# One hybrid transformer layer with modulation, two attention paths and gated MLP

A Trainium2 kernel in Tile, and a series of changes to it. Each change is traced through the code, then its result is given.

The kernel normalises and modulates 512 tokens, runs two attention paths and an output projection, and finishes with a gated convolutional MLP, using matmuls on high and low parts of each operand. In the MLP, `up_post` turns each up-projection bank into a `y` tile and queues the splitting of the gated values in `work`, which `step(3)` drains three items at a time in list order. The down-projection forms seven block products over three `phase` calls and a closing loop, accumulating in the banks `bR`, `bW`, `bS` and `bV`; `park` sends some stationary operands to `pk34` and `pk22` in HBM, and `load_s34` and `load_a22` bring them back. Weight forms come from the generator `forms`, a few ahead of the product that uses them. Tiles take slots from tagged pools (`t2` has nine, `raw` two, `g` thirty-five), and tracked dependencies generate every semaphore between vector, scalar, tensor engine and DMA queues.

## The inputs

The reference program's inputs, by name, type and shape:

~~~text
x: float32 [1, 512, 1024]
c: float32 [1, 1024]
positions: int32 [1, 512]
w_ada: float32 [1, 1024, 6144]
b_ada: float32 [1, 6144]
norm1_g: float32 [1, 1024]
w_in: float32 [1, 1024, 3352]
lb_logits: float32 [2, 512]
hg_norm_g: float32 [1, 128]
q_norm_g: float32 [1, 64]
k_norm_g: float32 [1, 3, 64]
pe_cmp: float32 [1, 2, 32, 64]
w_cmp1: float32 [1, 2, 2048, 256]
w_cmp2: float32 [1, 2, 256, 64]
w_out: float32 [1, 1024, 1024]
norm2_g: float32 [1, 1024]
w_up: float32 [1, 1024, 5632]
conv_w: float32 [1, 3, 5632]
conv_b: float32 [1, 5632]
w_down: float32 [1, 2816, 1024]
~~~

## The kernel

This version passes the check below. Parts that the changes do not touch are left out, as marked.

~~~python
from contextlib import ExitStack
import numpy as np
import concourse.bass as bass
import concourse.tile as tile
from concourse import mybir
from concourse._compat import with_exitstack
F32 = mybir.dt.float32
F32R = mybir.dt.float32r
BF16 = mybir.dt.bfloat16
I32 = mybir.dt.int32
U8 = mybir.dt.uint8
AF = mybir.ActivationFunctionType
ALU = mybir.AluOpType
AX = mybir.AxisListType
PSUM = bass.MemoryType.PSUM
P = 128
T = 512
NT = T // P
D = 1024
KT = D // P
FF = 2816
NFF = FF // P
EPS = 1e-6
NEG = -1e30
HD = 64
NCMP = 31
WARM = 8
WARM2 = 8
WARM3 = 8
NJ = NFF // 2
NQ = NJ // 2 + 1
ORDERS = [[(q, e) for q in range(NQ - 2) for e in es] + [(q, e) for e in (0, 1) for q in (NQ - 2, NQ - 1)]
          for es in ((0, 1), (1, 0))]
SCRATCH = 1024
LAG = 4
PREP = ('sq2 sq3 rq2 rq3', '', 'nq0', 'fq0', 'nq1', '', 'lq0', 'fq1', 'nq2', '', 'lq1', 'fq2', 'nq3', 'lq2', 'fq3',
        'lq3', 'sk0 rk0 sk1 rk1', 'nk0 fk0 sk2 rk2', 'nk1 fk1 sk3 rk3', 'lk0 nk2 fk2', 'lk1 nk3 fk3 sa0 ra0',
        'sa1 ra1 lk2 na0 fa0', 'sa2 ra2 lk3 na1 fa1', 'sa3 ra3 la0 na2 fa2', '', 'la1 na3 fa3', '', 'la2', '', 'la3',
        '', '')
ROWS = (0, 1, 2, 3, 5)
QUICK = (0, 7)
FLV = ((0, 0), (2, 0), (3, 0))
FIRST = ("X X X X A Q A F Q A x0 x1 x2 x3 x0 x1 V x0 x1 f00 f01 f10 f11 x2 f00 f00 f01 f01 f10 f10",
         "f11 f11 x3 x2 f20 s0 x3 s0 s0 f20 f30 f30 c0 f21 f31 w0 h0 h0 w0 h0 f20 f30 f21 f21 f31 f31 Z Z q0 Z",
         "s1 s1 q0 s1 g0 T Q g0 F c1 w1 Z w1 h1 h1 A q0 Q e0 e0 s2 s2 q1 s2 c2 q1 g1 g1 w2 M",
         "h2 e1 w3 w2 q1 h2 T w3 A q1 e2 s4 s3 F s3 e1 s3 q2 c3 q2 s4 e2 h3 s4 q2 g2 q2 Q s4 A",
         "h3 q3 Q s4 e3 q3 s4 g2 A s4 q3 s4 c4 T w4 e3 w4 h4 Q F s5 s5 A q3 s5 h4 c5 s6 q4 T",
         "w5 h5 Q w6 e4 q4 s6 q4 s6 w5 g3 s6 s6 I h5 s6 s6 s6 e4 g3 q4 q5 q5 s7 c6 e5 s7 q5 q5 h6",
         "w6 s7 w7 s7 e5 h6 s7 q6 s7 s7 s7 e6 w7 q6 c7 h7 q6 T q6 B h7 h7 e6 e7 T T q7 T G T",
         "T q7 q7 e7 q7 T",)
EPOS = 1
VLAG = 1
ADL = 1
ADAS = (3, 4, 2)
ADW = 1024
ORDER = ("ppdsdddpsdddpdpspdpdpppppddpdsdpppdddpdsdpsdddpdpdpdddpddddpppdadaappaadldappasdddadadppapddaadlsada",
# ... lines 57 to 59 left out
LEVELS = (1, 2, 4, 8, 16, 32, 64)
C_IDENT = 0
C_INV = 128
C_LMASK = 136
C_CMASK = C_LMASK + sum(P // n for n in LEVELS)
C_CAUS = C_CMASK + NT * 32
C_BLK = C_CAUS + P
C_ANY = C_BLK + 4
C_DIAG = C_ANY + NT
C_COLS = C_DIAG + P // 4
ROPE_INV = [1.0, 0.1939227432012558, 0.03760603070259094, 0.007292664609849453,
# ... lines 71 to 92 left out
def hybrid_layer_kernel(ctx: ExitStack, tc: tile.TileContext, d: dict, out: bass.AP, dbg=None):
    nc = tc.nc
    ve, sc, gp, pe, sp = nc.vector, nc.scalar, nc.gpsimd, nc.tensor, nc.sync
    cst = ctx.enter_context(tc.tile_pool(name="cst", bufs=1))
    gran = ctx.enter_context(tc.tile_pool(name="gran", bufs=35))
    wp = ctx.enter_context(tc.tile_pool(name="wp", bufs=2))
    tp = ctx.enter_context(tc.tile_pool(name="tp", bufs=2))
    sm = ctx.enter_context(tc.tile_pool(name="sm", bufs=4))
    psum = ctx.enter_context(tc.tile_pool(name="psum", bufs=8, space=PSUM))
    hbm = ctx.enter_context(tc.tile_pool(name="hbm", bufs=1, space=bass.MemoryType.DRAM))
    ctx.enter_context(tc.manual_schedule())
    uid = [0]
    def nm(s):
        uid[0] += 1
        return f"{s}_{uid[0]}"
    def G(shape, dt=F32, s="g"):
        return gran.tile([P] + list(shape), dt, tag="g", name=nm(s))
    def PS(s="ps"):
        return psum.tile([P, 512], F32, tag="b", name=nm(s))
    def TMP(shape, dt=F32, tag="tmp"):
        n = 1
        for a in shape[1:]:
            n *= a
        if n > 256:
            return tp.tile(shape, dt, tag="t2", name=nm(tag), bufs=9)
        return tp.tile(shape, dt, tag="t1", name=nm(tag), bufs=4)
    def SM(shape, tag, dt=F32):
        return sm.tile(shape, dt, tag=tag, name=nm(tag))
    def f32(ap):
        return ap.bitcast(F32)
    def split(hi, lo, src, eng=None):
        sc.copy(hi, src)
        (eng or ve).tensor_tensor(lo, src, f32(hi), ALU.subtract)
    def mm3(o, ah, al, bh, bl, start, stop):
        pe.matmul(o, ah, bh, start=start, stop=False, skip_group_check=True)
        pe.matmul(o, ah, bl, start=False, stop=False, skip_group_check=True)
        pe.matmul(o, al, bh, start=False, stop=stop, skip_group_check=True)
    def dump(name, ap):
        if dbg is not None:
            o = nc.dram_tensor("dbg_" + name, ap.shape, F32, kind="ExternalOutput").ap()
            sp.dma_start(o, f32(ap))
            dbg.append(name)
    def chain(*gens):
        for g in gens:
            yield from g
    x_view = d["x"].rearrange("b (i p) c -> p (b i) c", p=P)
# ... lines 139 to 141 left out
    wu_view = d["w_up"].rearrange("b (k p) c -> p (b k) c", p=P)
    wd_view = d["w_down"].rearrange("b (k p) c -> p (b k) c", p=P)
    w1_view = d["w_cmp1"].rearrange("b v (m p) c -> p (b v) m c", p=P)
    out_view = out.rearrange("b (i p) c -> p (b i) c", p=P)
    def load(name, shape, *pieces):
        return name, shape, pieces
    def cols256(name, view, col, k0=0, nk=KT):
        return load(name, [nk, 256], (slice(None), view[:, k0:k0 + nk, col:col + 256]))
    loads = [load("q0", [4, 512], (slice(None), win_view[:, 0:4, 2048:2560])),
             load("q4", [4, 512], (slice(None), win_view[:, 4:8, 2048:2560])),
             *[load(f"kv{k0}", [4, 512], (slice(None), win_view[:, k0:k0 + 4, 2816:3328])) for k0 in (0, 4)]]
    for k0 in (0, 4):
        loads.append(load(f"a{k0}", [4, 280], ((slice(None), slice(None), slice(0, 256)),
                                               win_view[:, k0:k0 + 4, 2560:2816]),
                          ((slice(None), slice(None), slice(256, 280)), win_view[:, k0:k0 + 4, 3328:3352])))
    loads += [cols256("hq0", win_view, 0), cols256("hf1", win_view, 768), cols256("hq1", win_view, 256)]
    hv_view = win_view[:, :, 1024:1536].rearrange("p k (h j e) -> p k h j e", h=2, j=2)
    for p in range(2):
        loads += [load(f"w1{m}", [2, 4, 256], *[((slice(None), b), w1_view[:, b, 4 * m:4 * m + 4, :])
                                                for b in range(2)]) for m in (2 * p, 2 * p + 1)]
        loads.append(load(f"hv{'eo'[p]}", [KT, 256], *[((slice(None), slice(None), slice(P * h, P * h + P)),
                                                      hv_view[:, :, h, p]) for h in range(2)]))
    loads += [cols256(f"hg{p}", win_view, 1536 + 256 * p) for p in range(2)]
    for c in range(2):
        loads += [load(f"{n}{c}", [4, 512], (slice(None), wo_view[:, k0:k0 + 4, 512 * c:512 * c + 512]))
                  for n, k0 in (("on", 4), ("oh", 0))]
    for f in range(NFF):
        loads.append(load(f"up{f}", [2, KT, P], *[((slice(None), s), wu_view[:, :, s * FF + f * P:s * FF + (f + 1) * P])
                                                  for s in range(2)]))
    for a in range(2):
        loads += [load(f"d{'ab'[a]}{q}", [min(2, NJ - 2 * q), D],
                       (slice(None), wd_view[:, 4 * q + a:min(4 * q + a + 3, NFF):2])) for q in range(NQ)]
    for q in range(NQ):
        loads += [load(f"d{n}{q}", [min(2, NJ - 2 * q), 512],
                       (slice(None), wd_view[:, 4 * q + a:min(4 * q + a + 3, NFF):2, 512:D])) for a, n in ((0, "x"), (1, "y"))]
    issued = []
    def issue():
        if len(issued) < len(loads):
            name, shape, pieces = loads[len(issued)]
            if name[0] == "d" and shape[0] * shape[1] <= 1024:
                raw = G(shape, s="rawd")
            else:
                raw = wp.tile([P] + shape, F32, tag="raw", name=nm("raw"))
            for sl, src in pieces:
                sp.dma_start(raw[sl], src)
            issued.append(raw)
    taken = [0]
    def take(name):
        i = taken[0]
        assert loads[i][0] == name, (loads[i][0], name)
        while len(issued) < min(i + (5 if loads[min(len(issued), len(loads) - 1)][0][0:2] in ("dx", "dy") else 2), len(loads)):
            issue()
        taken[0] += 1
        return issued[i]
    def parts(raw, eng=None, g=False):
        if g:
            hi, lo = (G(list(raw.shape)[1:], F32R, s="wg") for _ in range(2))
        else:
            hi = wp.tile(list(raw.shape), F32R, tag="whi", name=nm("whi"))
            lo = wp.tile(list(raw.shape), F32R, tag="wlo", name=nm("wlo"))
        split(hi, lo, raw, eng)
        return hi, lo
    made = [0]
    def form(src):
        made[0] += 1
        if made[0] % 3 != 2:
            return parts(src)
        t = wp.tile([P, 2] + list(src.shape)[1:], F32R, tag="aw", name=nm("w3"), bufs=1)
        split(t[:, 0], t[:, 1], src)
        return t[:, 0], t[:, 1]
    ahead = []
    def piece(g=False):
        name, _, _ = loads[taken[0] - 1] if ahead_raw else loads[taken[0]]
        if not ahead_raw:
            raw = take(name)
            if name.startswith(("hq", "hf", "hg", "hvo")):
                ahead_raw.extend(raw[:, :, j * P:(j + 1) * P] for j in range(2))
            elif name.startswith("up"):
                ahead_raw.extend(raw[:, s] for s in range(2))
            elif raw.shape[1] == 4 and raw.shape[2] == 256:
                ahead_raw.append(raw)
            else:
                n = raw.shape[1] // 2 if raw.shape[2] == 256 else 2
                ahead_raw.extend(raw[:, a:a + n] for a in range(0, raw.shape[1], n))
        raw = ahead_raw.pop(0)
        ahead.append(form(raw) if name.startswith("up") else parts(raw, None, g))
    ahead_raw = []
    def next_parts(more=True, g=False):
        if not ahead:
            piece(g)
        w = ahead.pop(0)
        if more:
            piece()
        return w
    crow = cst.tile([8, P], F32, name="crow")
    sp.dma_start(crow, d["c"].rearrange("b (k p) -> (b k) p", p=P))
    cb = cst.tile([P, C_COLS], F32, name="cb")
# ... lines 239 to 242 left out
    vrow = cst.tile([72, P], F32, name="vrow")
# ... lines 244 to 249 left out
    def load_ada():
        k = len(ada)
        r = []
        for half in range(2):
            t = G([4, 2, P], s="ada")
            for e in range(2):
                sp.dma_start(t[:, :, e], ada_first[:, 4 * half:4 * half + 4, e, k * P:(k + 1) * P])
            r.append(t)
        ada.append(r)
    xs = []
    def load_x():
        xs.append(G([D], s="x"))
        sp.dma_start(xs[-1], x_view[:, len(xs) - 1])
    raw_f = []
    raw_q = []
    def load_q():
        k = len(raw_q)
        if k % 4 == 0:
            issued.append(wp.tile([P, 4, 512], F32, tag="raw", name=nm("raw")))
        sp.dma_start(issued[k // 4][:, k % 4], win_view[:, k, 2048:2560])
        raw_q.append(issued[k // 4][:, k % 4])
    def load_f():
        k = len(raw_f)
        if k % 2 == 0:
            gf[0] = G([4, 256], s="rawf")
        raw_f.append(gf[0][:, k % 2 * 2:k % 2 * 2 + 2])
        sp.dma_start(raw_f[-1], win_view[:, 2 * k:2 * k + 2, 512:768])
    gf = [None]
    taken[0] = 2
    posi = cst.tile([P, NT], I32, name="posi")
    gains = cst.tile([P, 4, HD], F32, name="gains")
    hgg = cst.tile([P, 1], F32, name="hgg")
    def load_small():
        sp.dma_start(posi, d["positions"].rearrange("b (i p) -> p (b i)", p=P))
        sp.dma_start(gains[:, 0], d["q_norm_g"][0].partition_broadcast(P))
        sp.dma_start(gains[:, 1:4], d["k_norm_g"][0].partition_broadcast(P))
        sp.dma_start(hgg, d["hg_norm_g"].rearrange("b e -> e b"))
    ones = cst.tile([P, P], F32, name="ones")
# ... lines 288 to 291 left out
    for _ in range(WARM):
        pe.matmul(warm, wrm[:, 0:P], wrm, start=True, stop=True)
    mhalf = cst.tile([P, 16], F32, name="mhalf")
    ve.memset(mhalf, -0.5)
    vps = PS()
    pe.transpose(vps[:, 0:8], crow, ident[0:8, 0:8])
    csig = cst.tile([P, 8], F32, name="csig")
    sc.activation(csig, vps[:, 0:8], AF.Tanh, scale=0.5)
    cs = cst.tile([P, 8], F32, name="cs")
    ve.scalar_tensor_tensor(cs, csig, 1.0, vps[:, 0:8], ALU.add, ALU.mult)
    ve.tensor_scalar(cs, cs, 0.5, None, ALU.mult)
    cs32 = cst.tile([P, KT, 32], F32, name="cs32")
    ve.tensor_copy(cs32, cs.unsqueeze(2).to_broadcast([P, KT, 32]))
    sel = cst.tile([P, 1], F32, name="sel")
# ... lines 306 to 308 left out
    for _ in range(WARM2):
        pe.matmul(warm, wrm[:, 0:P], wrm, start=True, stop=True)
    pe.transpose(vps[:, 8:80], vrow, ident[0:72, 0:72])
    for _ in range(WARM3):
        pe.matmul(warm, wrm[:, 0:P], wrm, start=True, stop=True)
    vt = cst.tile([P, 72], F32, name="vt")
    bsc1 = cst.tile([P, 8], F32, name="bsc1")
    ss1 = cst.tile([P, NT], F32, name="ss1")
    rs1 = cst.tile([P, NT], F32, name="rs1")
    def rstd(o, s, scale, eps):
        n = s.shape[-1]
        ve.tensor_scalar(o, s, scale, eps, ALU.mult, ALU.add)
        gp.tensor_tensor(o, o, mhalf[:, 0:n], ALU.pow)
    xnT = [G([2, T], s="xnT") for _ in range(4)]
    def xn_flip(i, half):
        ps = PS()
        for k in range(4):
            kk = half * 4 + k
            pe.transpose(ps[:, k * P:(k + 1) * P], xs[i][:, kk * P:(kk + 1) * P], ident)
        return ps.rearrange("p (e k t) -> p e k t", e=2, k=2)
    def xn_out(i, half, copy, ps, es=(0, 1)):
        for e in es:
            copy(xnT[2 * half + e][:, :, i * P:(i + 1) * P], ps[:, e])
    sa1 = cst.tile([P, 2, 8], F32, name="sa1")
    sh1, a1 = sa1[:, 0], sa1[:, 1]
    hT = []
    def ada_first_row(k):
        c0 = k % 2 * 256
        for half in range(2):
            for j in range(4):
                g = 32 * j
                pe.matmul(rows[g:g + 32, c0:c0 + 256], cs32[:, 4 * half + j],
                          ada[k][half][:, j].rearrange("p e c -> p (e c)"),
                          start=(half == 0), stop=(half == 1), skip_group_check=True)
            yield
        t = TMP([P, 2, P], tag="row")
# ... lines 345 to 358 left out
    def ada_col(k):
        t, one = arow.pop(k)
        ps = adcs[0][:, k % 2 * 256:k % 2 * 256 + 256]
        for e in range(2):
            if one is sel:
                pe.transpose(ps[:, e * P:e * P + P], t[:, e], ident)
            else:
                pe.matmul(ps[:, e:e + 1], t[:, e], one, start=True, stop=True)
        if one is not sel:
            return ps
        ve.tensor_reduce(sa1[:, :, k], ps.rearrange("p (e g c) -> p e g c", e=2, g=4)[:, :, :, 0], AX.X, ALU.add)
        return sa1[:, :, k]
    def h_scale(k, adc):
        ve.tensor_tensor(sh1[:, k:k + 1], adc[:, 0:1], vt[:, k:k + 1], ALU.add)
        ve.scalar_tensor_tensor(a1[:, k:k + 1], adc[:, 1:2], bsc1[:, k:k + 1], vt[:, 48 + k:49 + k],
                                ALU.add, ALU.mult)
    def h_tile(k):
        h = G([2, T], F32R, s="hT")
        xk = xnT[k // 2][:, k % 2]
        for sl in (slice(0, 256), slice(256, 512)) if k == 0 else (slice(0, 512),):
            sc.activation(h[:, 0, sl] if k in QUICK else xk[:, sl], xk[:, sl], AF.Identity, bias=sh1[:, k:k + 1],
                          scale=a1[:, k:k + 1])
        if k not in QUICK:
            sc.copy(h[:, 0], xk)
        yield
# ... lines 384 to 391 left out
    identr = cst.tile([P, P], F32R, name="identr")
    onesr = cst.tile([P, P], F32R, name="onesr")
    bsc2 = cst.tile([P, 8], F32, name="bsc2")
    lbv = cst.tile([P, 4], F32, name="lbv")
    fc1 = cst.tile([P, 4], F32, name="fc1")
    fc2 = cst.tile([P, 4], F32, name="fc2")
    fc2n = cst.tile([P, 4], F32, name="fc2n")
    def gate_tables():
        sc.copy(identr, ident)
        sc.copy(onesr, ones)
        ve.tensor_scalar(bsc2, vt[:, 32:40], 1.0, None, ALU.add)
        ve.tensor_tensor(lbv, vt[:, 64:68], vt[:, 68:72], ALU.subtract)
        sc.activation(lbv, lbv, AF.Tanh, scale=0.5)
        ve.tensor_scalar(fc1, lbv, 0.25, 0.75, ALU.mult, ALU.add)
        ve.tensor_scalar(fc2, lbv, -0.25, 0.25, ALU.mult, ALU.add)
        ve.tensor_scalar(fc2n, fc2, -1.0, None, ALU.mult)
    sn = cst.tile([P, NT, 8], F32, name="sn")
    co = cst.tile([P, NT, 8], F32, name="co")
    ctab = G([NT, 4, HD], s="ctab")
    stab = cst.tile([P, NT, 4, 16], F32, name="stab")
    ang = cst.tile([P, NT, 8], F32, name="ang")
    def all_tables():
# ... lines 414 to 417 left out
        posf = cst.tile([P, NT], F32, name="posf")
# ... lines 419 to 421 left out
        rnd = cst.tile([P, NT, 8], F32, name="rnd")
        MAGIC = 12582912.0
# ... lines 424 to 460 left out
    def first_weights(k):
        wq[k] = G([2, 512], F32R, s="wq")
        sc.copy(wq[k][:, 0], raw_q[k])
        yield
        ve.tensor_tensor(wq[k][:, 1], raw_q[k], f32(wq[k][:, 0]), ALU.subtract)
        yield
    def warm_up(n):
        for _ in range(n):
            pe.matmul(warm, wrm[:, 0:P], wrm, start=True, stop=True)
    def first_gates(p):
        wf[p] = G([2, 2, 256], F32R, s="wf")
        sc.copy(wf[p][:, 0], raw_f[p])
        yield
        ve.tensor_tensor(wf[p][:, 1], raw_f[p], f32(wf[p][:, 0]), ALU.subtract)
        yield
# ... lines 476 to 479 left out
    def x_square(i):
        sq = TMP([P, D], BF16, tag="sq")
        sc.activation(sq, xs[i], AF.Square, accum_out=ss1[:, i:i + 1])
    def x_rstd(i):
        rstd(rs1[:, i:i + 1], ss1[:, i:i + 1], 1.0 / D, EPS)
    def x_scale(i):
        ve.tensor_scalar(xs[i], xs[i], rs1[:, i:i + 1], None, ALU.mult)
    fl = {}
    def x_tile(i):
        x_square(i)
        yield
        x_rstd(i)
        yield
        x_scale(i)
        yield
    def x_flip(i, half):
        fl[i, half] = xn_flip(i, half)
        yield
        for e in range(2):
            xn_out(i, half, ve.tensor_copy if (i, half) in FLV else sc.copy, fl[i, half], (e,))
            yield
    def first_col(k):
        h_scale(k, ada_col(k))
        yield
# ... lines 504 to 514 left out
    def first_f(k):
        for j in range(2):
            sl = slice(j * P, (j + 1) * P)
            w = wf[k // 2]
            mm3(accf[j], w[:, 0, k % 2, sl], w[:, 1, k % 2, sl], hT[k][:, 0], hT[k][:, 1], k == 0, k == KT - 1)
            yield
    def vector_rows():
        ve.tensor_copy(vt, vps[:, 8:80])
        ve.tensor_scalar(bsc1, vt[:, 8:16], 1.0, None, ALU.add)
        yield
    def each(f):
        while True:
            f()
            yield
# ... lines 529 to 547 left out
    assert len(hT) == KT and not arow
    def proj_tok(res, more=True):
        a = [PS("pt") for _ in range(2)]
        for r in range(2):
            hi, lo = next_parts(more or r == 0)
            for i in range(NT):
# ... lines 554 to 561 left out
                yield
    def proj_T(res, more=True):
        for j in range(2):
            a = PS("pT")
# ... lines 566 to 572 left out
    def squares(u):
        t, g = u[0].shape[1:3]
        sq = TMP([P, t, g, HD], tag="sqh")
        sc.activation(sq, u[0], AF.Square)
        return [u, sq]
    def root(n):
        u, sq = n
        t, g = u[0].shape[1:3]
        ss = SM([P, t, g], "hss")
        ve.tensor_reduce(ss, sq, AX.X, ALU.add)
        r = SM([P, t, g], "hrs")
        rstd(r.rearrange("p t g -> p (t g)"), ss.rearrange("p t g -> p (t g)"), 1.0 / HD, EPS)
        n[1] = r
# ... lines 586 to 615 left out
    HG = [[None] * 3 for _ in range(2)]
# ... lines 617 to 626 left out
    def hg_query(pr, j, a):
        if j == 0:
            HG[pr][2] = G([2, T], s="hgQ")
        th = TMP([P, T])
        sc.activation(th, a, AF.Tanh, scale=0.5)
        ve.scalar_tensor_tensor(HG[pr][2][:, j], th, 1.0, a, ALU.add, ALU.mult)
    QS = []
# ... lines 634 to 649 left out
    KK = {}
    VV = G([NT, 2, 2, HD], s="VV")
# ... lines 652 to 665 left out
        def copy_v(n):
            sc.copy(VV[:, i], a[:, :, 1])
            if not KK:
                for g in range(2):
                    for e in range(2):
                        KK[g, e] = G([NT, 2, P], F32R, s="KK")
# ... lines 672 to 682 left out
    gates = cst.tile([P, NT, 24], F32, name="gates")
# ... lines 684 to 697 left out
        def copy_vg(n):
            th = SM([P, 24], "gth")
            sc.activation(th, acca[i][:, 256:280], AF.Tanh, scale=0.5)
            ve.tensor_scalar(gates[:, i], th, 0.5, 0.5, ALU.mult, ALU.add)
            vd = TMP([P, 2, 2, HD], tag="vd")
            sc.copy(vd, acca[i][:, P:2 * P].rearrange("p (g e) -> p g e", e=HD).unsqueeze(2)
                    .to_broadcast([P, 2, 2, HD]))
            n.append(vd)
# ... lines 706 to 728 left out
    pet = cst.tile([P, 32], F32, name="pet")
    KC = cst.tile([P, 2, 2, 32], F32R, name="KC")
    BD = cst.tile([P, 2, 4, HD], F32, name="BD")
    FL = []
# ... lines 733 to 793 left out
    def attn_units():
        us = []
        for i in range(NT):
            for h in range(0, 8, 2):
                us += [(i, h + a, bs) for bs in (((0, 1),) if i < 2 else ((0,), (1,))) for a in range(2)]
            if i:
                us += [(j, None, None) for j in ((0, 1) if i == 1 else (i,))]
        return us
# ... lines 802 to 816 left out
    def cmp_norm(i, s3):
        su = SM([P, 8], "csu")
        ve.tensor_reduce(su, s3, AX.X, ALU.add)
        ve.reciprocal(su, su)
        gv = gates[:, i].rearrange("p (h b) -> p h b", b=3)
        ve.scalar_tensor_tensor(su, su, cb[:, C_ANY + i:C_ANY + i + 1], gv[:, :, 0], ALU.mult, ALU.mult)
        ve.tensor_tensor(s3, s3, su.unsqueeze(2).to_broadcast([P, 8, 32]), ALU.mult)
# ... lines 824 to 941 left out
    def early_keys(KS, L):
        e = TMP([P, T], tag="hgE")
        (ps_, _), (js, _) = KS.ap[0], KS.ap[1]
        sc.copy(e.rearrange("p (n j l) -> p j n l", j=2, l=L),
                bass.AP(KS.tensor, KS.offset, [(ps_, P), (js + L, 2), (2 * L, T // (2 * L)), (1, L)]))
        return e
    hg_own = []
    def hg_levels(pr, res):
        TT, KS, QP = HG[pr]
        AD = G([2, NT, P], s="hgA")
        if pr == 0:
            own = wp.tile([P, 2, T], F32, tag="xin", name=nm("own"), bufs=1)
# ... lines 954 to 964 left out
        E = early_keys(KS, 1)
# ... lines 966 to 989 left out
        L = 1
        while L < P:
# ... lines 992 to 1005 left out
            if 2 * L < P and EPOS == 0:
                E = early_keys(KS, 2 * L)
# ... lines 1008 to 1013 left out
            if 2 * L < P and EPOS == 1:
                E = early_keys(KS, 2 * L)
# ... lines 1016 to 1019 left out
            if 2 * L < P and EPOS == 2:
                E = early_keys(KS, 2 * L)
# ... lines 1022 to 1032 left out
        S = G([2, 3, P], s="hgS")
# ... lines 1034 to 1044 left out
    HV = [None] * 2
    HGT = [None] * 2
    def hg_value_out(hb, a):
        if hb == 0:
            HV[0] = G([NT, 256], s="hv")
        sc.copy(HV[0][:, 2 * hb:2 * hb + 2], a.rearrange("p (i c) -> p i c", i=2))
    def hg_value_odd():
        vts = []
        def out(h, a):
            v = TMP([P, NT, P], tag="hvT")
            sc.copy(v, a.rearrange("p (i t) -> p i t", i=NT)[:, :, ::-1])
            vts.append((h, v))
        def flip_out():
            h, v = vts.pop()
            if h == 0:
                HV[1] = G([NT, 256], s="hv")
            ps = PS()
            for i in range(NT):
                pe.transpose(ps[:, i * P:(i + 1) * P], v[:, i], ident)
            sc.copy(HV[1][:, :, h * P:(h + 1) * P], ps.rearrange("p (i c) -> p i c", i=NT))
# ... lines 1065 to 1068 left out
    def hg_gate_out(pr):
        def f(j, a):
            if j == 0:
                HGT[pr] = G([2, T], s="hgt")
            th = TMP([P, T])
            sc.activation(th, a, AF.Tanh, scale=0.5)
            ve.scalar_tensor_tensor(HGT[pr][:, j], th, 1.0, a, ALU.add, ALU.mult)
        return f
# ... lines 1077 to 1079 left out
    def hg_mix(i):
        ps = PS("hgo")
        for h in range(4):
            AD, QP, S = As[h // 2]
# ... lines 1084 to 1115 left out
    def ada_load():
        if len(aws) < len(ada_rows):
            if not aws:
                aw_[0] = wp.tile([P, 2, D], F32, tag="aw", name=nm("aw"), bufs=1)
            s, k = ada_rows[len(aws)]
            raw = aw_[0][:, len(aws) % 2]
            sp.dma_start(raw, ada_view[:, k, s * D:(s + 1) * D])
            aws.append(raw)
# ... lines 1124 to 1170 left out
    cmask = cst.tile([P, 512], BF16, name="cmask")
    adr = hbm.tile([2, D], F32, name="adr")
    def cols_load():
        r = TMP([16, P], tag="acol")
        sp.dma_start(r, adr.rearrange("s (k p) -> (s k) p", p=P))
        return r
    def cols_sum(r):
        ps = PS()
        pe.transpose(ps[:, 0:16], r, ident[0:16, 0:16])
        ve.tensor_tensor(sh2, ps[:, 0:8], vt[:, 24:32], ALU.add)
        ve.tensor_tensor(a2, ps[:, 8:16], bsc2, ALU.add)
        ve.tensor_tensor(a2, a2, vt[:, 56:64], ALU.mult)
    def ada_last(s, res):
        for q in range(2):
# ... lines 1185 to 1202 left out
            ps = PS()
            pe.matmul(ps, onesr, hi, start=True, stop=False)
            pe.matmul(ps, onesr, lo, start=False, stop=True)
            sc.copy(res[:, q * 512:(q + 1) * 512], ps)
            yield
# ... lines 1208 to 1210 left out
    KN, KH = (4, 5, 6, 7), (0, 1, 2, 3)
    def out_weights(name, c, k0):
        raw = take(f"{name}{c}")
        for e in (0, 2):
            hi = G([2, 512], F32R, s="woh")
            lo = G([2, 512], F32R, s="wol")
            split(hi, lo, raw[:, e:e + 2])
            for b in range(2):
                wo[c, k0 + e + b] = hi[:, b], lo[:, b]
    def out_mm(i, c, ks):
        if (i, c) not in ohs:
            ohs[i, c] = PS("oh")
        for k in ks:
            m = (mixN if k > 3 else mixH)[i]
            mm3(ohs[i, c], m[:, 0, k % 4], m[:, 1, k % 4], *wo[c, k], k == KN[0], k == KH[-1])
    a2 = cst.tile([P, 8], F32, name="a2")
    sh2 = cst.tile([P, 8], F32, name="sh2")
# ... lines 1228 to 1230 left out
    def late():
        for _ in range(4):
            yield
        out_weights("on", 0, 4)
        yield
    def part(g, n):
        for _ in range(n):
            if next(g, g) is g:
                return
            yield
# ... lines 1241 to 1246 left out
    for _ in range(2):
        ada_load()
    hq1 = proj_T(lambda j, a: hg_query(1, j, a))
    hv0 = proj_tok(hg_value_out)
    dense = chain(proj_kv(), proj_a(), proj_T(lambda j, a: hg_query(0, j, a)),
                  proj_T(lambda j, a: hg_forget(1, j, a)), cmp_flat(), part(hq1, 4), cmp_hidden(0), cmp_hidden(1),
                  hq1, part(hv0, 4), cmp_hidden(2), cmp_hidden(3), hv0, hg_value_odd(), proj_T(hg_gate_out(0)),
                  proj_T(hg_gate_out(1), False), late())
    streams = {"d": dense, "p": prep(PREP), "a": attention(adas), "c": cmp_out(), "s": ada_sums(),
               "l": hg_levels(0, As[0]), "m": hg_levels(1, As[1])}
    for row in ORDER:
        for step in row:
            next(streams[step], None)
    for g in streams.values():
        assert next(g, g) is g
    assert len(summed) == 3
    for _ in adas:
        pass
# ... lines 1265 to 1267 left out
    ss2 = cst.tile([P, NT, 2], F32, name="ss2")
    rs2 = cst.tile([P, NT], F32, name="rs2")
    hxs = {}
    x1d = hbm.tile([P, NT, D], F32, name="x1d")
    def out_sum(i, half):
        cols = slice(half * 512, half * 512 + 512)
        tt = TMP([P, T])
        ve.tensor_tensor(tt, ohs.pop((i, half)), gt1[:, cols], ALU.mult)
        ve.tensor_tensor(x1[i][:, cols], x1[i][:, cols], tt, ALU.add)
        sq = TMP([P, T], tag="sq")
        sc.activation(sq, x1[i][:, cols], AF.Square, accum_out=ss2[:, i, half:half + 1])
    def out_norm(i):
        ve.tensor_tensor(ss2[:, i, 0:1], ss2[:, i, 0:1], ss2[:, i, 1:2], ALU.add)
        rstd(rs2[:, i:i + 1], ss2[:, i, 0:1], 1.0 / D, EPS)
    def out_scale(i):
        hxs[i] = G([D], s="hx")
        for h in range(2):
            sl = slice(512 * h, 512 * h + 512)
            ve.tensor_scalar(hxs[i][:, sl], x1[i][:, sl], rs2[:, i:i + 1], None, ALU.mult)
    hps = {}
    def h2_flip(i):
        hx = hxs.pop(i)
        for half in range(2):
            hps[half] = PS()
            for k in range(4):
                kk = half * 4 + k
                pe.transpose(hps[half][:, k * P:(k + 1) * P], hx[:, kk * P:(kk + 1) * P], ident)
# ... lines 1295 to 1304 left out
    def h2_split(i):
        if not h2T:
            h2T.extend((G([2, T], F32R, s="h2h"), G([2, T], F32R, s="h2l")) for _ in range(KT // 2))
        sl = slice(i * P, (i + 1) * P)
        for q, (hi, lo) in enumerate(h2T):
            split(hi[:, :, sl], lo[:, :, sl], h2t[q // 2][:, q % 2 * 2:q % 2 * 2 + 2])
    cv = cst.tile([P, 176], F32, name="cv")
# ... lines 1312 to 1322 left out
    def conv_weights():
        for r, crw in enumerate(crws):
            ps = PS()
            pe.transpose(ps[:, 0:88], crw, ident[0:88, 0:88])
            ve.tensor_copy(cv[:, r * 88:(r + 1) * 88], ps[:, 0:88])
    for i in range(NT):
        x1.append(G([D], s="x1"))
        sp.dma_start(x1[i], x_view[:, i])
    next(gate1)
    hg_mix(0)
    next(gate1)
    hg_mix(1)
    out_mm(0, 0, KN)
# ... lines 1336 to 1360 left out
    us = {}
    ys = {}
    wts = {}
    def up_mm(st, sl, ks=range(KT)):
        if st not in us:
            us[st] = PS("u")
            if st not in wts:
                wts[st] = next_parts(st < nst - 2)
        hi, lo = wts[st]
        for k in ks:
            mm3(us[st][:, sl], hi[:, k], lo[:, k], h2T[k // 2][0][:, k % 2, sl], h2T[k // 2][1][:, k % 2, sl], k == 0,
                k == KT - 1)
    def up_post(st):
        f, s = divmod(st, 2)
        u = us.pop(st)
        step(3)
        c = s * NFF + f
        y = TMP([P, T], tag="y")
        sc.activation(y, u, AF.Identity, bias=cv[:, 132 + c:133 + c], scale=cv[:, 88 + c:89 + c])
        ve.scalar_tensor_tensor(y[:, 1:], u[:, :T - 1], cv[:, 44 + c:45 + c], y[:, 1:], ALU.mult, ALU.add)
        ve.scalar_tensor_tensor(y[:, 2:], u[:, :T - 2], cv[:, c:c + 1], y[:, 2:], ALU.mult, ALU.add)
        ys[s] = y
        if s == 0:
            sc.activation(y, y, AF.Silu)
        else:
            ve.tensor_tensor(ys[0], ys[0], y, ALU.mult)
            g_parts(f, ys[0])
    gP = {}
    gQ = {}
    evens = {}
    work = []
    h1, h2 = slice(0, 256), slice(256, 512)
    pk34 = hbm.tile([P, NJ, 2, 2, 256], F32, name="pk34")
    pk22 = hbm.tile([P, NJ, 2, 256], F32, name="pk22")
    def step(n):
        for _ in range(min(n, len(work))):
            fn, *a = work.pop(0)
            fn(*a)
    def g_parts(f, y):
        j, odd = divmod(f, 2)
        tt = ve.tensor_tensor
        if not odd:
            gP[j] = G([2, 2, 256], F32R, s="gP")
            s4 = G([4, 256], s="s4")
            work.extend([(split, gP[j][:, 0, 0], gP[j][:, 0, 1], y[:, h1]),
                         (tt, s4[:, 2], y[:, h1], y[:, h2], ALU.subtract)])
            evens[0] = y, s4
            return
        e, s4 = evens.pop(0)
        s12, s34 = s4[:, 0:2], s4[:, 2:4]
        gQ[j] = G([2, 2, 256], F32R, s="gQ")
        st22 = TMP([P, 2, 256], F32R, tag="st22")
        st34 = G([2, 2, 256], F32R, s="st34")
        work.extend([(tt, s12[:, 0], e[:, h2], y[:, h2], ALU.add),
                     (tt, s12[:, 1], s12[:, 0], e[:, h1], ALU.subtract),
                     (tt, s34[:, 1], y[:, h1], s12[:, 1], ALU.subtract),
                     (split, gQ[j][:, 0, 0], gQ[j][:, 0, 1], y[:, h1]),
                     (split, st22[:, 0], st22[:, 1], y[:, h2]),
                     (split, gP[j][:, 1, 0], gP[j][:, 1, 1], s12[:, 0]),
                     (split, gQ[j][:, 1, 0], gQ[j][:, 1, 1], s12[:, 1]),
                     (split, st34[:, 0], st34[:, 1], s34),
                     (park, j, st22, st34)])
    def park(j, st22, st34):
        sc.dma_start(pk22[:, j], f32(st22))
        sc.dma_start(pk34[:, j], f32(st34))
    keep = {}
    S34 = {}
    A22 = {}
    rest = []
    srcs = {}
    def sum_a(q):
        raw = take(f"da{q}")
        b11, b12 = raw[:, :, 0:512], raw[:, :, 512:D]
        keep[q] = G([raw.shape[1], 512], s="keep")
        ve.tensor_tensor(keep[q], b12, b11, ALU.subtract)
        srcs[q] = b11, keep[q], None
    def sum_b(q):
        raw = take(f"db{q}")
        b21, b22 = raw[:, :, 0:512], raw[:, :, 512:D]
        ve.tensor_tensor(keep[q], b22, keep[q], ALU.subtract)
        srcs[q] = keep[q], b21, lambda: ve.tensor_tensor(keep[q], b21, keep[q], ALU.subtract)
    def sum_c(q):
        b12, b22 = take(f"dx{q}"), take(f"dy{q}")
        ve.tensor_tensor(b12, b22, b12, ALU.subtract)
        srcs[q] = b12, b22, None
    def forms():
        for n, sum_ in enumerate((sum_a, sum_b, sum_c)):
            for k, (q, e) in enumerate(ORDERS[n > 0]):
                if q not in [z for z, _ in ORDERS[n > 0][:k]]:
                    for z in (q, q + 1) if q == NQ - 2 else (q,):
                        if z < NQ and not (q == NQ - 1):
                            sum_(z)
                    if k == 0:
                        yield None
                w = form(srcs[q][e])
                if q in [z for z, _ in ORDERS[n > 0][:k]] and srcs[q][2]:
                    srcs[q][2]()
                yield w
        for q in range(NQ):
            yield form(keep[q])
    def load_s34(j):
        if j < NJ:
            S34[j] = G([2, 2, 256], F32R, s="S34")
            sp.dma_start(f32(S34[j]), pk34[:, j])
    def load_a22(q):
        n = min(2, NJ - 2 * q)
        A22[q] = G([n, 2, 256], F32R, s="A22")
        sp.dma_start(f32(A22[q]), pk22[:, 2 * q:2 * q + n])
    def load_rest():
        rest.append(G([D], s="rest"))
        sp.dma_start(rest[-1], x1d[:, len(rest) - 1])
    def stat(n, j, a):
        sl = slice(a * P, a * P + P)
        t = {1: lambda: gP[j][:, 0], 5: lambda: gP[j][:, 1], 2: lambda: gQ[j][:, 0], 6: lambda: gQ[j][:, 1],
             7: lambda: S34[j][:, :, 0], 3: lambda: S34[j][:, :, 1], 4: lambda: A22[j // 2][:, j % 2]}[n]()
        return t[:, 0, sl], t[:, 1, sl]
    def product(bank, n, q, w, start=False, rows=False):
        hi, lo = w
        bs = range(min(2, NJ - 2 * q))
        for a, b in [(a, b) for a in range(2) for b in bs] if rows else [(a, b) for b in bs for a in range(2)]:
            mm3(bank[a], *stat(n, 2 * q + b, a), hi[:, b], lo[:, b], start and q + b == 0, False)
    ready = []
    source = forms()
    def sums_first():
        if next(source, None) is not None:
            raise AssertionError
    def look():
        w = next(source, False)
        if w is None:
            w = next(source)
        if w is not False:
            ready.append(w)
    def dn_out(acc, i, half, c0=0, c1=512):
        cols = slice(half * 512 + c0, half * 512 + c1)
        t = TMP([P, T])[:, 0:c1 - c0]
        ve.tensor_tensor(t, acc[:, c0:c1], gt2[:, cols], ALU.mult)
        ve.tensor_tensor(t, t, rest[i][:, cols], ALU.add)
        sp.dma_start(out_view[:, i, cols], t)
    gt2 = wp.tile([P, D], F32, tag="xin", name="gt2", bufs=1)
    ada2 = ada_last(5, gt2)
    lo_half, hi_half, full = slice(0, 256), slice(256, 512), slice(0, 512)
    nst = 2 * NFF
    for i in range(NT):
        out_mm(i, 1, KN + KH)
        if i == 0:
            conv_weights()
        if i:
            h2_flip(i - 1)
            wts[i - 1] = next_parts(False)
        out_sum(i, 1)
        sc.dma_start(x1d[:, i], x1[i])
# ... lines 1512 to 1529 left out
    piece()
    up_post(0)
    for st in range(3, nst):
        up_mm(st, full)
        if st >= nst - 2:
            look()
        up_post(st - 2)
        if st % 3:
            next(ada2, None)
    look()
    up_post(nst - 2)
    bR, bW, bS, bV = ([PS("dn") for _ in range(2)] for _ in range(4))
    def phase(n, xb, x, yb, y, done, each):
        seen = set()
        for q, e in ORDERS[n > 0]:
            w = ready.pop(0)
            product((xb, yb)[e], (x, y)[e], q, w, n == 0)
            if q not in seen:
                seen.add(q)
                each(q)
            if (q, e) == (NQ - 1, 0):
                if n < 2:
                    sums_first()
                done()
            look()
    def end_a():
        for a in range(2):
            sc.copy(bS[a], bR[a])
    def end_b():
        for a in range(2):
            ve.tensor_tensor(bV[a], bR[a], w5[a], ALU.add)
    def end_c():
        for a in range(2):
            ve.tensor_tensor(bW[a], bR[a], w5[a], ALU.add)
    def each_a(q):
        if q == 0:
            up_post(nst - 1)
        else:
            step(3)
            load_s34(q - 1)
    def each_b(q):
        load_s34(q + NQ - 1)
    def gate(q):
        ve.tensor_tensor(keep[q], keep[q], gt2[:, 0:512].unsqueeze(1).to_broadcast(list(keep[q].shape)), ALU.mult)
    def each_c(q):
        if q in (1, 2):
            load_rest()
        if q in (2, 3):
            gate(q + 2)
        if q in (3, 4):
            dn_out(bS[q - 3], q - 3, 0)
        load_a22(q)
    phase(0, bR, 1, bW, 5, end_a, each_a)
    w5 = [TMP([P, T], tag="w5") for _ in range(2)]
    for a in range(2):
        sc.copy(w5[a], bW[a])
    phase(1, bR, 6, bS, 2, end_b, each_b)
    phase(2, bR, 7, bV, 3, end_c, each_c)
    outs = [(bV[0], 0, 1), (bV[1], 1, 1), (bW[0], 2, 1), (bW[1], 3, 1)]
    lead = slice(0, 512)
    ws = []
    for q in range(NQ):
        w = ready.pop(0)
        if q < 2:
            load_rest()
        if q < NQ - 2:
            product(bR, 4, q, w, rows=q == NQ - 3)
            look()
            dn_out(*outs[q])
        else:
            ws += [(hi[:, b], lo[:, b], 2 * q + b) for hi, lo in [w] for b in range(min(2, NJ - 2 * q))]
    for a in range(2):
        t = TMP([P, T])
        ve.tensor_tensor(t, bR[a], gt2[:, lead], ALU.mult)
        ve.tensor_tensor(rest[2 + a][:, lead], rest[2 + a][:, lead], t, ALU.add)
    for bank, a, cols in ((bS[0], 0, lead), (bS[1], 1, slice(0, 256)), (bV[0], 1, slice(256, 512))):
        for n, (hi, lo, j) in enumerate(ws):
            mm3(bank[:, cols], *stat(4, j, a), hi[:, cols], lo[:, cols], n == 0, n == len(ws) - 1)
        t = rest[2 + a][:, cols]
        ve.tensor_tensor(t, bank[:, cols], t, ALU.add)
        sp.dma_start(out_view[:, 2 + a, cols], t)
_INS = ["x", "c", "positions", "w_ada", "b_ada", "norm1_g", "w_in", "lb_logits", "hg_norm_g", "q_norm_g",
        "k_norm_g", "pe_cmp", "w_cmp1", "w_cmp2", "w_out", "norm2_g", "w_up", "conv_w", "conv_b", "w_down"]
def kernel(**inputs):
    import concourse.bacc as bacc
    from concourse.bass_utils import run_bass_kernel_spmd
    nc = bacc.Bacc("TRN2", target_bir_lowering=False, num_devices=1, dynamic_dma_scratch_size=SCRATCH)
    arrays, d = {}, {}
    for name in _INS + ["consts"]:
        a = shape_constants() if name == "consts" else np.ascontiguousarray(inputs[name])
        arrays[f"in_{name}"] = a
        d[name] = nc.dram_tensor(f"in_{name}", a.shape, mybir.dt.from_np(a.dtype), kind="ExternalInput").ap()
    out = nc.dram_tensor("out_x", (1, T, D), F32, kind="ExternalOutput").ap()
    with tile.TileContext(nc) as tc:
        hybrid_layer_kernel(tc, d, out)
    r = run_bass_kernel_spmd(nc, [arrays], core_ids=[0])
    return r.results[0]["out_x"]
~~~

## The check

Each version is built for the chip and then run in the instruction-level simulator with its race detector on. The run must end, and the outputs must be finite and agree with the reference within bounds. A version can fail by a data race (a PSUM bank conflict among them), a semaphore race, a deadlock, NaN or inf, wrong values, a read of memory that it has not written, or a refusal by the build. The simulator fills memory that was never written with NaN and refuses most reads of bytes that still belong to an earlier tile. Tile gives a tile its slot at its first write; tiles of one tag take their slots in the order in which the code first writes them, while other ready work may be reordered; a deadlock over slots is found when the kernel is built.

## Change 1, to the kernel above

This one passes the check and is taken as given; a later change starts from it.

~~~diff
--- before.py
+++ after.py
@@ -1401,13 +1401,13 @@
         tt = ve.tensor_tensor
         if not odd:
             gP[j] = G([2, 2, 256], F32R, s="gP")
-            s4 = G([4, 256], s="s4")
+            s34 = TMP([P, 2, 256], tag="s34")
             work.extend([(split, gP[j][:, 0, 0], gP[j][:, 0, 1], y[:, h1]),
-                         (tt, s4[:, 2], y[:, h1], y[:, h2], ALU.subtract)])
-            evens[0] = y, s4
+                         (tt, s34[:, 0], y[:, h1], y[:, h2], ALU.subtract)])
+            evens[0] = y, s34
             return
-        e, s4 = evens.pop(0)
-        s12, s34 = s4[:, 0:2], s4[:, 2:4]
+        e, s34 = evens.pop(0)
+        s12 = TMP([P, 2, 256], tag="s12")
         gQ[j] = G([2, 2, 256], F32R, s="gQ")
         st22 = TMP([P, 2, 256], F32R, tag="st22")
         st34 = G([2, 2, 256], F32R, s="st34")
~~~

## Change 2, to the kernel above

~~~diff
--- before.py
+++ after.py
@@ -29,8 +29,7 @@
 WARM3 = 8
 NJ = NFF // 2
 NQ = NJ // 2 + 1
-ORDERS = [[(q, e) for q in range(NQ - 2) for e in es] + [(q, e) for e in (0, 1) for q in (NQ - 2, NQ - 1)]
-          for es in ((0, 1), (1, 0))]
+SEQ = [q for q in range(NQ - 2) for _ in range(2)] + [NQ - 2, NQ - 1] * 2
 SCRATCH = 1024
 LAG = 4
 PREP = ('sq2 sq3 rq2 rq3', '', 'nq0', 'fq0', 'nq1', '', 'lq0', 'fq1', 'nq2', '', 'lq1', 'fq2', 'nq3', 'lq2', 'fq3',
@@ -171,9 +170,8 @@
     for a in range(2):
         loads += [load(f"d{'ab'[a]}{q}", [min(2, NJ - 2 * q), D],
                        (slice(None), wd_view[:, 4 * q + a:min(4 * q + a + 3, NFF):2])) for q in range(NQ)]
-    for q in range(NQ):
-        loads += [load(f"d{n}{q}", [min(2, NJ - 2 * q), 512],
-                       (slice(None), wd_view[:, 4 * q + a:min(4 * q + a + 3, NFF):2, 512:D])) for a, n in ((0, "x"), (1, "y"))]
+    loads += [load(f"dc{q}", [min(4, NFF - 4 * q), 512], (slice(None), wd_view[:, 4 * q:min(4 * q + 4, NFF), 512:D]))
+              for q in range(NQ)]
     issued = []
     def issue():
         if len(issued) < len(loads):
@@ -189,7 +187,7 @@
     def take(name):
         i = taken[0]
         assert loads[i][0] == name, (loads[i][0], name)
-        while len(issued) < min(i + (5 if loads[min(len(issued), len(loads) - 1)][0][0:2] in ("dx", "dy") else 2), len(loads)):
+        while len(issued) < min(i + 2, len(loads)):
             issue()
         taken[0] += 1
         return issued[i]
@@ -1427,35 +1425,33 @@
     S34 = {}
     A22 = {}
     rest = []
-    srcs = {}
-    def sum_a(q):
+    def prep_a(q):
         raw = take(f"da{q}")
         b11, b12 = raw[:, :, 0:512], raw[:, :, 512:D]
         keep[q] = G([raw.shape[1], 512], s="keep")
         ve.tensor_tensor(keep[q], b12, b11, ALU.subtract)
-        srcs[q] = b11, keep[q], None
-    def sum_b(q):
+        yield form(b11)
+        yield form(keep[q])
+    def prep_b(q):
         raw = take(f"db{q}")
         b21, b22 = raw[:, :, 0:512], raw[:, :, 512:D]
         ve.tensor_tensor(keep[q], b22, keep[q], ALU.subtract)
-        srcs[q] = keep[q], b21, lambda: ve.tensor_tensor(keep[q], b21, keep[q], ALU.subtract)
-    def sum_c(q):
-        b12, b22 = take(f"dx{q}"), take(f"dy{q}")
+        yield form(keep[q])
+        yield form(b21)
+        ve.tensor_tensor(keep[q], b21, keep[q], ALU.subtract)
+    def prep_c(q):
+        raw = take(f"dc{q}")
+        b12, b22 = raw[:, 0::2], raw[:, 1::2]
         ve.tensor_tensor(b12, b22, b12, ALU.subtract)
-        srcs[q] = b12, b22, None
+        yield form(b12)
+        yield form(b22)
     def forms():
-        for n, sum_ in enumerate((sum_a, sum_b, sum_c)):
-            for k, (q, e) in enumerate(ORDERS[n > 0]):
-                if q not in [z for z, _ in ORDERS[n > 0][:k]]:
-                    for z in (q, q + 1) if q == NQ - 2 else (q,):
-                        if z < NQ and not (q == NQ - 1):
-                            sum_(z)
-                    if k == 0:
-                        yield None
-                w = form(srcs[q][e])
-                if q in [z for z, _ in ORDERS[n > 0][:k]] and srcs[q][2]:
-                    srcs[q][2]()
-                yield w
+        for prep_ in (prep_a, prep_b, prep_c):
+            gens = [prep_(q) for q in range(NQ)]
+            for n, q in enumerate(SEQ):
+                yield next(gens[q])
+                if q in SEQ[:n]:
+                    next(gens[q], None)
         for q in range(NQ):
             yield form(keep[q])
     def load_s34(j):
@@ -1481,15 +1477,13 @@
             mm3(bank[a], *stat(n, 2 * q + b, a), hi[:, b], lo[:, b], start and q + b == 0, False)
     ready = []
     source = forms()
-    def sums_first():
-        if next(source, None) is not None:
-            raise AssertionError
     def look():
-        w = next(source, False)
-        if w is None:
-            w = next(source)
-        if w is not False:
+        w = next(source, None)
+        if w is not None:
             ready.append(w)
+    def get():
+        look()
+        return ready.pop(0)
     def dn_out(acc, i, half, c0=0, c1=512):
         cols = slice(half * 512 + c0, half * 512 + c1)
         t = TMP([P, T])[:, 0:c1 - c0]
@@ -1536,22 +1530,21 @@
         up_post(st - 2)
         if st % 3:
             next(ada2, None)
-    look()
     up_post(nst - 2)
     bR, bW, bS, bV = ([PS("dn") for _ in range(2)] for _ in range(4))
-    def phase(n, xb, x, yb, y, done, each):
+    def phase(xb, x, yb, y, start=False, done=None, each=None):
         seen = set()
-        for q, e in ORDERS[n > 0]:
-            w = ready.pop(0)
-            product((xb, yb)[e], (x, y)[e], q, w, n == 0)
+        for n, q in enumerate(SEQ):
+            w = get()
             if q not in seen:
                 seen.add(q)
-                each(q)
-            if (q, e) == (NQ - 1, 0):
-                if n < 2:
-                    sums_first()
-                done()
-            look()
+                product(xb, x, q, w, start)
+                if each:
+                    each(q)
+                if q == NQ - 1:
+                    done()
+            else:
+                product(yb, y, q, w, start)
     def end_a():
         for a in range(2):
             sc.copy(bS[a], bR[a])
@@ -1574,27 +1567,26 @@
     def each_c(q):
         if q in (1, 2):
             load_rest()
-        if q in (2, 3):
-            gate(q + 2)
         if q in (3, 4):
             dn_out(bS[q - 3], q - 3, 0)
         load_a22(q)
-    phase(0, bR, 1, bW, 5, end_a, each_a)
+        if q >= NQ - 2:
+            gate(q)
+    phase(bR, 1, bW, 5, True, end_a, each_a)
     w5 = [TMP([P, T], tag="w5") for _ in range(2)]
     for a in range(2):
         sc.copy(w5[a], bW[a])
-    phase(1, bR, 6, bS, 2, end_b, each_b)
-    phase(2, bR, 7, bV, 3, end_c, each_c)
+    phase(bR, 6, bS, 2, False, end_b, each_b)
+    phase(bR, 7, bV, 3, False, end_c, each_c)
     outs = [(bV[0], 0, 1), (bV[1], 1, 1), (bW[0], 2, 1), (bW[1], 3, 1)]
     lead = slice(0, 512)
     ws = []
     for q in range(NQ):
-        w = ready.pop(0)
+        w = get()
         if q < 2:
             load_rest()
         if q < NQ - 2:
             product(bR, 4, q, w, rows=q == NQ - 3)
-            look()
             dn_out(*outs[q])
         else:
             ws += [(hi[:, b], lo[:, b], 2 * q + b) for hi, lo in [w] for b in range(min(2, NJ - 2 * q))]
~~~

The change builds the down-projection weight forms with one generator per `q`, loads `dx` and `dy` together as `dc`, and moves the `gate` calls to the last two `q`. Two things are to be checked: whether each `raw` slot is read out before a later load in `take` needs it, and whether `keep[4]` and `keep[5]` are final and gated before `form(keep[q])` reads them.

For `q` below 5, `da`, `db` and `dc` hold 2048 elements per partition and rotate through the two `raw` slots; `q` 5 holds 1024 and goes to `G`. `take` issues one load ahead, so taking piece q+1 loads q+2 into the slot of q. For `q` 0 to 3 `SEQ` visits `q` twice running, and `next(gens[q], None)` runs the closing subtraction of `prep_b` before the next generator calls `take`.

`SEQ` ends 4, 5, 4, 5. `take` of `db5` loads `dc0` into the slot of `db3`, already read. `dc1` needs the slot of `db4` and is issued by `take` of `dc0`, after both closing subtractions. `db1` needs that of `da4`, whose second form reads only `keep[4]`.

Number forms and products from 0. Two early `look()` calls plus `get` put form m+2 ahead of product m. The last subtraction into `keep[5]` precedes form 24, so product 22. `gate(4)` and `gate(5)` follow products 32 and 33. `form(keep[4])` and `form(keep[5])` are forms 40 and 41, ahead of products 38 and 39: final, and gated once.

Verdict: it passes the check.

Result: the version passed the check.

## Change 3, to the kernel above

~~~diff
--- before.py
+++ after.py
@@ -1370,7 +1370,7 @@
         for k in ks:
             mm3(us[st][:, sl], hi[:, k], lo[:, k], h2T[k // 2][0][:, k % 2, sl], h2T[k // 2][1][:, k % 2, sl], k == 0,
                 k == KT - 1)
-    def up_post(st):
+    def up_post(st, silu=True):
         f, s = divmod(st, 2)
         u = us.pop(st)
         step(3)
@@ -1380,9 +1380,9 @@
         ve.scalar_tensor_tensor(y[:, 1:], u[:, :T - 1], cv[:, 44 + c:45 + c], y[:, 1:], ALU.mult, ALU.add)
         ve.scalar_tensor_tensor(y[:, 2:], u[:, :T - 2], cv[:, c:c + 1], y[:, 2:], ALU.mult, ALU.add)
         ys[s] = y
-        if s == 0:
+        if s == 0 and silu:
             sc.activation(y, y, AF.Silu)
-        else:
+        if s:
             ve.tensor_tensor(ys[0], ys[0], y, ALU.mult)
             g_parts(f, ys[0])
     gP = {}
@@ -1419,6 +1419,7 @@
                      (split, gP[j][:, 1, 0], gP[j][:, 1, 1], s12[:, 0]),
                      (split, gQ[j][:, 1, 0], gQ[j][:, 1, 1], s12[:, 1]),
                      (split, st34[:, 0], st34[:, 1], s34),
+                     (lambda: None,),
                      (park, j, st22, st34)])
     def park(j, st22, st34):
         sc.dma_start(pk22[:, j], f32(st22))
@@ -1537,21 +1538,17 @@
         if st % 3:
             next(ada2, None)
     look()
-    up_post(nst - 2)
+    up_post(nst - 2, False)
     bR, bW, bS, bV = ([PS("dn") for _ in range(2)] for _ in range(4))
     def phase(n, xb, x, yb, y, done, each):
-        seen = set()
-        for q, e in ORDERS[n > 0]:
-            w = ready.pop(0)
-            product((xb, yb)[e], (x, y)[e], q, w, n == 0)
-            if q not in seen:
-                seen.add(q)
-                each(q)
+        for k, (q, e) in enumerate(ORDERS[n > 0]):
+            product((xb, yb)[e], (x, y)[e], q, ready.pop(0), n == 0)
             if (q, e) == (NQ - 1, 0):
                 if n < 2:
                     sums_first()
                 done()
             look()
+            each(k)
     def end_a():
         for a in range(2):
             sc.copy(bS[a], bR[a])
@@ -1561,41 +1558,48 @@
     def end_c():
         for a in range(2):
             ve.tensor_tensor(bW[a], bR[a], w5[a], ALU.add)
-    def each_a(q):
-        if q == 0:
+    def each_a(k):
+        if k == 0:
+            sc.activation(ys[0], ys[0], AF.Silu)
+        elif k == 1:
             up_post(nst - 1)
+        elif k % 2 and k < 9:
+            step(3)
         else:
-            step(3)
-            load_s34(q - 1)
-    def each_b(q):
-        load_s34(q + NQ - 1)
+            load_s34(k // 2 - 1)
+    def each_b(k):
+        if k % 2:
+            load_s34(k // 2 + NQ - 2)
+        elif k == 10:
+            load_s34(NJ - 1)
     def gate(q):
         ve.tensor_tensor(keep[q], keep[q], gt2[:, 0:512].unsqueeze(1).to_broadcast(list(keep[q].shape)), ALU.mult)
-    def each_c(q):
-        if q in (1, 2):
+    def each_c(k):
+        if k in (0, 1, 2, 3):
             load_rest()
-        if q in (2, 3):
-            gate(q + 2)
-        if q in (3, 4):
-            dn_out(bS[q - 3], q - 3, 0)
-        load_a22(q)
+        if k in (4, 6):
+            gate(k // 2 + 2)
+        if k in (5, 7):
+            dn_out(bS[k // 2 - 2], k // 2 - 2, 0)
+        if k % 2 == 0:
+            load_a22(k // 2)
+        if k > 9:
+            dn_out(bW[k - 10], k - 8, 1)
     phase(0, bR, 1, bW, 5, end_a, each_a)
     w5 = [TMP([P, T], tag="w5") for _ in range(2)]
     for a in range(2):
         sc.copy(w5[a], bW[a])
     phase(1, bR, 6, bS, 2, end_b, each_b)
     phase(2, bR, 7, bV, 3, end_c, each_c)
-    outs = [(bV[0], 0, 1), (bV[1], 1, 1), (bW[0], 2, 1), (bW[1], 3, 1)]
     lead = slice(0, 512)
     ws = []
     for q in range(NQ):
         w = ready.pop(0)
-        if q < 2:
-            load_rest()
         if q < NQ - 2:
             product(bR, 4, q, w, rows=q == NQ - 3)
             look()
-            dn_out(*outs[q])
+            if q < 2:
+                dn_out(bV[q], q, 1)
         else:
             ws += [(hi[:, b], lo[:, b], 2 * q + b) for hi, lo in [w] for b in range(min(2, NJ - 2 * q))]
     for a in range(2):
@@ -1607,7 +1611,7 @@
             mm3(bank[:, cols], *stat(4, j, a), hi[:, cols], lo[:, cols], n == 0, n == len(ws) - 1)
         t = rest[2 + a][:, cols]
         ve.tensor_tensor(t, bank[:, cols], t, ALU.add)
-        sp.dma_start(out_view[:, 2 + a, cols], t)
+        (sc if cols.start == 0 and a else sp).dma_start(out_view[:, 2 + a, cols], t)
 _INS = ["x", "c", "positions", "w_ada", "b_ada", "norm1_g", "w_in", "lb_logits", "hg_norm_g", "q_norm_g",
         "k_norm_g", "pe_cmp", "w_cmp1", "w_cmp2", "w_out", "norm2_g", "w_up", "conv_w", "conv_b", "w_down"]
 def kernel(**inputs):
~~~

The change spreads the tail's side work over the twelve steps `k` of each phase, defers the last `Silu`, adds an empty `work` item and moves some outputs earlier. Two things are to be checked: whether the `step(3)` calls left in `each_a` empty `work` through the last `park`, and whether every `S34[j]` is loaded from a written `pk34[:, j]` before `stat` reads it.

An odd `f` now queues ten items: three `tt`, five `split`, `(lambda: None,)` and `(park, j, st22, st34)`. With the two even items a pair queues 12, and four `up_post` calls can remove 12, so the backlog is zero just before each odd `f` appends. `up_post(nst - 1)`, run at `k == 1`, therefore leaves exactly ten items for `j` = 10.

After that only `elif k % 2 and k < 9:` calls `step(3)`, at `k` = 3, 5 and 7. Nine items leave the list, the ninth being the empty one. At `k` = 9 and 11 the `else` branch runs and merely loads `S34[3]` and `S34[4]` once more. `park` for `j` = 10 stays in `work`.

`each_b` loads `j` = 4 to 9 at odd `k`; `park` for `j` = 9 ran inside `up_post(nst - 1)`, so those entries exist. At `k == 10` it calls `load_s34(NJ - 1)`, which reads `pk34[:, 10]`, all 128·2·2·256 elements of it never written. `pk22[:, 10]` is missing too, but `load_a22(5)` reads it only a phase later.

Verdict: it produces NaN or inf.

Result: the version produced NaN or inf.

~~~text
NonfiniteError: pk34_3607 has 131072 nan elements, 100%
~~~

## Change 4, on top of change 1

~~~diff
--- before.py
+++ after.py
@@ -1370,7 +1370,7 @@
         for k in ks:
             mm3(us[st][:, sl], hi[:, k], lo[:, k], h2T[k // 2][0][:, k % 2, sl], h2T[k // 2][1][:, k % 2, sl], k == 0,
                 k == KT - 1)
-    def up_post(st):
+    def up_post(st, silu=True):
         f, s = divmod(st, 2)
         u = us.pop(st)
         step(3)
@@ -1380,9 +1380,9 @@
         ve.scalar_tensor_tensor(y[:, 1:], u[:, :T - 1], cv[:, 44 + c:45 + c], y[:, 1:], ALU.mult, ALU.add)
         ve.scalar_tensor_tensor(y[:, 2:], u[:, :T - 2], cv[:, c:c + 1], y[:, 2:], ALU.mult, ALU.add)
         ys[s] = y
-        if s == 0:
+        if s == 0 and silu:
             sc.activation(y, y, AF.Silu)
-        else:
+        if s:
             ve.tensor_tensor(ys[0], ys[0], y, ALU.mult)
             g_parts(f, ys[0])
     gP = {}
@@ -1537,21 +1537,17 @@
         if st % 3:
             next(ada2, None)
     look()
-    up_post(nst - 2)
+    up_post(nst - 2, False)
     bR, bW, bS, bV = ([PS("dn") for _ in range(2)] for _ in range(4))
     def phase(n, xb, x, yb, y, done, each):
-        seen = set()
-        for q, e in ORDERS[n > 0]:
-            w = ready.pop(0)
-            product((xb, yb)[e], (x, y)[e], q, w, n == 0)
-            if q not in seen:
-                seen.add(q)
-                each(q)
+        for k, (q, e) in enumerate(ORDERS[n > 0]):
+            product((xb, yb)[e], (x, y)[e], q, ready.pop(0), n == 0)
             if (q, e) == (NQ - 1, 0):
                 if n < 2:
                     sums_first()
                 done()
             look()
+            each(k)
     def end_a():
         for a in range(2):
             sc.copy(bS[a], bR[a])
@@ -1561,41 +1557,46 @@
     def end_c():
         for a in range(2):
             ve.tensor_tensor(bW[a], bR[a], w5[a], ALU.add)
-    def each_a(q):
-        if q == 0:
+    def each_a(k):
+        if k == 0:
+            sc.activation(ys[0], ys[0], AF.Silu)
+        elif k == 1:
             up_post(nst - 1)
+        elif k % 2:
+            step(3)
         else:
-            step(3)
-            load_s34(q - 1)
-    def each_b(q):
-        load_s34(q + NQ - 1)
+            load_s34(k // 2 - 1)
+    def each_b(k):
+        if k % 2:
+            load_s34(k // 2 + NQ - 1)
     def gate(q):
         ve.tensor_tensor(keep[q], keep[q], gt2[:, 0:512].unsqueeze(1).to_broadcast(list(keep[q].shape)), ALU.mult)
-    def each_c(q):
-        if q in (1, 2):
+    def each_c(k):
+        if k in (0, 1, 2, 3):
             load_rest()
-        if q in (2, 3):
-            gate(q + 2)
-        if q in (3, 4):
-            dn_out(bS[q - 3], q - 3, 0)
-        load_a22(q)
+        if k in (4, 6):
+            gate(k // 2 + 2)
+        if k in (5, 7):
+            dn_out(bS[k // 2 - 2], k // 2 - 2, 0)
+        if k % 2 == 0:
+            load_a22(k // 2)
+        if k > 9:
+            dn_out(bW[k - 10], k - 8, 1)
     phase(0, bR, 1, bW, 5, end_a, each_a)
     w5 = [TMP([P, T], tag="w5") for _ in range(2)]
     for a in range(2):
         sc.copy(w5[a], bW[a])
     phase(1, bR, 6, bS, 2, end_b, each_b)
     phase(2, bR, 7, bV, 3, end_c, each_c)
-    outs = [(bV[0], 0, 1), (bV[1], 1, 1), (bW[0], 2, 1), (bW[1], 3, 1)]
     lead = slice(0, 512)
     ws = []
     for q in range(NQ):
         w = ready.pop(0)
-        if q < 2:
-            load_rest()
         if q < NQ - 2:
             product(bR, 4, q, w, rows=q == NQ - 3)
             look()
-            dn_out(*outs[q])
+            if q < 2:
+                dn_out(bV[q], q, 1)
         else:
             ws += [(hi[:, b], lo[:, b], 2 * q + b) for hi, lo in [w] for b in range(min(2, NJ - 2 * q))]
     for a in range(2):
@@ -1607,7 +1608,7 @@
             mm3(bank[:, cols], *stat(4, j, a), hi[:, cols], lo[:, cols], n == 0, n == len(ws) - 1)
         t = rest[2 + a][:, cols]
         ve.tensor_tensor(t, bank[:, cols], t, ALU.add)
-        sp.dma_start(out_view[:, 2 + a, cols], t)
+        (sc if cols.start == 0 and a else sp).dma_start(out_view[:, 2 + a, cols], t)
 _INS = ["x", "c", "positions", "w_ada", "b_ada", "norm1_g", "w_in", "lb_logits", "hg_norm_g", "q_norm_g",
         "k_norm_g", "pe_cmp", "w_cmp1", "w_cmp2", "w_out", "norm2_g", "w_up", "conv_w", "conv_b", "w_down"]
 def kernel(**inputs):
~~~

The change runs the tail's side work once per step `k` instead of once per `q`, defers the last `Silu` into `each_a`, and moves `load_rest` and the `bW` outputs into `each_c`. Two things are to be checked: whether `work` is drained through the last `park` before `load_s34` reads that `pk34` entry, and whether `bW` and `rest` are complete when `each_c` calls `dn_out` on them.

A pair `j` queues 2 + 9 items. `up_post(nst - 2)` runs the last three of `j` = 9, its `park` included. `up_post(nst - 1)` at `k == 1` runs the two even items of `j` = 10 and appends nine, after `each_a(0)` has applied `Silu` to `ys[0]`. `step(3)` at `k` = 3, 5 and 7 removes all nine, so `park` for `j` = 10 is issued at `k` = 7 of the first phase. `each_a` loads `j` = 0 to 4 at even `k` from 2 to 10; `each_b` loads 5 to 10 at odd `k`. `pk34[:, 10]` is thus read a phase after its write, and the tracked dependency on `pk34` orders the two DMAs.

In the third phase `(NQ - 1, 0)` is step 9, where every `bR` product is in and `end_c` writes `bW`; nothing writes `bW` afterwards. `dn_out(bW[k - 10], k - 8, 1)` runs at 10 and 11. `load_rest` runs at 0 to 3, filling `rest[0]` to `rest[3]`; `dn_out` first reads them at 5. The `bW` calls use columns 512 and up of `rest[2]` and `rest[3]`, apart from the later update of `lead`.

Verdict: it passes the check.

Result: the version passed the check.

## Change 5, on top of change 2

~~~diff
--- before.py
+++ after.py
@@ -1399,13 +1399,13 @@
         tt = ve.tensor_tensor
         if not odd:
             gP[j] = G([2, 2, 256], F32R, s="gP")
-            s4 = G([4, 256], s="s4")
+            s34 = TMP([P, 2, 256], tag="s34")
             work.extend([(split, gP[j][:, 0, 0], gP[j][:, 0, 1], y[:, h1]),
-                         (tt, s4[:, 2], y[:, h1], y[:, h2], ALU.subtract)])
-            evens[0] = y, s4
+                         (tt, s34[:, 0], y[:, h1], y[:, h2], ALU.subtract)])
+            evens[0] = y, s34
             return
-        e, s4 = evens.pop(0)
-        s12, s34 = s4[:, 0:2], s4[:, 2:4]
+        e, s34 = evens.pop(0)
+        s12 = TMP([P, 2, 256], tag="s12")
         gQ[j] = G([2, 2, 256], F32R, s="gQ")
         st22 = TMP([P, 2, 256], F32R, tag="st22")
         st34 = G([2, 2, 256], F32R, s="st34")
@@ -1567,6 +1567,8 @@
     def each_c(q):
         if q in (1, 2):
             load_rest()
+        if q in (2, 3):
+            gate(q + 2)
         if q in (3, 4):
             dn_out(bS[q - 3], q - 3, 0)
         load_a22(q)
~~~

The change replaces the `s4` tile by `TMP` tiles `s34` and `s12`, and adds calls `gate(q + 2)` at `q` 2 and 3 to `each_c`. Two things are to be checked: whether the slots of tag `t2` suffice for the tiles that queued `work` holds, and whether `keep[4]` and `keep[5]` are multiplied by `gt2` exactly once before `form(keep[q])`.

`s34`, `s12`, `st22` and each `y` hold 512 elements per partition and share the nine `t2` slots. In steady state four `up_post` calls first write seven of them. The longest-lived, the even `y`, is last read when six others have been first written after it; the first pair's `s34` also sees six. Every last reader is issued before a ninth later tile needs the slot, so the slots suffice for the tiles printed.

The version it starts from already ends `each_c` with `if q >= NQ - 2:` and `gate(q)`; `NQ` is 6, so this gates `keep[4]` at `q` 4 and `keep[5]` at `q` 5. The added lines call `gate(4)` at `q` 2 and `gate(5)` at `q` 3. `gate` multiplies in place, so each tile takes the factor `gt2[:, 0:512]` twice.

All four calls fall in the third phase, and `form(keep[4])` and `form(keep[5])` are made in the last loop over `q`. Their products, `j` = 8 to 10, reach `rest` through `bS[0]`, `bS[1]` and `bV[0]` with `gt2` squared, spoiling columns 0 to 511 of tokens 256 to 511.

Verdict: it gives wrong values.

Result: the version gave wrong values.

~~~text
output 0 (1, 512, 1024): relative error 4.689e-01 (under 2e-2 is asked for); farthest at (0, 262, 459): -2054.77783203125 for 591.8615112304688
~~~
